# A change to a kernel

A Trainium2 kernel in raw Bass. Each change is traced through the code before it is run; then its result is given, and at the end why.

## The inputs

From the reference program:

~~~python
D_MODEL = 1024
BATCH = 1
SEQ = 512
DEPTH = 2
N_GROUPS = 4
GROUP = D_MODEL // N_GROUPS
CHUNK = 64
HGRN_HEADS = 4
GLA_HEADS = 4
GLA_KEY = GROUP // (2 * GLA_HEADS)
GLA_GATE_RANK = 16
GLA_GATE_NORM = 16.0
RWKV_HEADS = 4
RWKV_HEAD = GROUP // RWKV_HEADS
RWKV_DECAY_RANK = 64
RWKV_A_RANK = 64
RWKV_V_RANK = 32
RWKV_GATE_RANK = 160
RWKV_LNX_EPS = 64e-5
RET_HEADS = 4
RET_KEY = GROUP // RET_HEADS
ROPE_BASE = 10000.0
HGRN_COLS = (GROUP, GROUP, GROUP, GROUP)
GLA_COLS = (GLA_HEADS * GLA_KEY, GLA_HEADS * GLA_KEY, GROUP, GLA_GATE_RANK, GROUP)
RWKV_COLS = (GROUP, GROUP, GROUP, RWKV_DECAY_RANK, RWKV_A_RANK, RWKV_GATE_RANK)
RET_COLS = (GROUP, GROUP, GROUP, GROUP)
MIXER_COLS = (sum(HGRN_COLS), sum(GLA_COLS), sum(RWKV_COLS), sum(RET_COLS))
IN_COLS = sum(MIXER_COLS)
FFN_DENSE = 2816
N_EXPERTS = 8
TOP_K = 2
FFN_EXPERT = 1408
N_DENSE = (DEPTH + 1) // 2
N_MOE = DEPTH // 2
DN_ALPHA = (2.0 * DEPTH) ** 0.25
DN_BETA = (8.0 * DEPTH) ** -0.25
DEPTH_2 = 1
def setup_inputs(seed=0):
    out = dict(first_inputs(seed))
    for name, value in second_inputs(seed + 1).items():
        if name != "x":
            out[name + "_2"] = value
    return out
def setup_inputs(seed=0):
    import zlib
    import numpy as np
    out = dict(_drawn_inputs(seed))
    spreads = {}
    factors = {'hgrn_lb_logits': 2.89,
     'hgrn_norm_g': 21.505,
     'gla_gate_b': 3.937,
     'gla_norm_g': 18.705,
     'rwkv_w2': 3.565,
     'rwkv_a0': 3.14,
     'rwkv_k_k': 8.0,
     'rwkv_k_a': 5.276,
     'rwkv_r_k': 4.347,
     'rwkv_lnx_g': 28.781,
     'rwkv_lnx_b': 8.0,
     'rwkv_v0': 61.192,
     'conv_b_2': 2.984,
     'b_rg_2': 40.306,
     'b_ig_2': 22.272,
     'sinks_2': 4.179,
     'ffn2_post_g_2': 3.734,
     'rwkv_v1': 8.0,
     'rwkv_v2': 8.0}
    for name, (base, spread) in spreads.items():
        noise = np.random.default_rng([zlib.crc32(name.encode()), seed]).standard_normal(out[name].shape)
        drawn = base * np.exp(spread * noise) if base else spread * noise
        out[name] = jnp.asarray(drawn.astype(out[name].dtype))
    for name, factor in factors.items():
        out[name] = (out[name] * factor).astype(out[name].dtype)
    return out
~~~

## The kernel

This version passes the check below. Parts that the changes do not touch are left out, as marked.

~~~python
import numpy as np
import concourse.bass as bass
from concourse import mybir
F32 = mybir.dt.float32
I32 = mybir.dt.int32
U32 = mybir.dt.uint32
ACT = mybir.ActivationFunctionType
ALU = mybir.AluOpType
AX = mybir.AxisListType
P = 128
SEQ = 512
D = 1024
TT = SEQ // P
DT = D // P
HALF = 512
GROUP = 256
NHEAD = 4
HD = 64
LEVELS = 7
# ... lines 20 to 28 left out
HQ, HF, GQ, GK, RR, RK, RV, RWA, RG, RQ, RKK = 0, 2, 4, 5, 6, 8, 10, 12, 13, 15, 17
# ... lines 30 to 34 left out
IN_UNITS = [two_tiles(HQ), two_tiles(HF), [("T", 0, 0, 256)], [("T", 256, 0, 256)], two_tiles(GQ),
            [("T", 512, 0, 256)], [("T", 768, 0, 256)], two_tiles(RR), two_tiles(RK), two_tiles(RV),
            two_tiles(RWA), [("F", LOW, 0, 128)], two_tiles(RQ), two_tiles(RKK), [("T", 1024, 0, 256)], [("T", 1280, 0, 256)]]
# ... lines 38 to 42 left out
IN2_UNITS = [two_tiles(2 * i) for i in range(7)] + [[("T", 0, 0, 128)]]
# ... lines 44 to 85 left out
LVT = 0
DIAG = LEVELS
# ... lines 88 to 91 left out
RET_D, RET_Q, RET_K, RET_C = 0, 512, 512 + 2 * P, 512 + 4 * P
# ... lines 93 to 95 left out
        self.sem, self.base, self.sent = nc.alloc_semaphore(name), 0, 0
    def up(self, n=1, times=1):
        self.sent += n * times
        return self.sem, n
    def at(self, n):
        return self.sem, self.base + n
# ... lines 102 to 108 left out
    def link(self, ins):
        self(ins)
        self.wait()
class Kernel:
    def __init__(self, nc, ap):
        self.nc, self.ap, self.counts = nc, ap, {}
        base = (nc.sbuf_base + 31) // 32 * 32
        self.placed = 0
        def place(name, n, at=None, dt=F32):
# ... lines 118 to 146 left out
        self.PS = nc.alloc_psum_tensor("psum", [P, 8 * HALF], F32)
        self.MASK = self.B[:, 0:NCI * P].bitcast(I32)
        self.VF = self.B[:, NCI * P:NCI * P + 1024]
        self.SWAP = self.B[:, NCI * P + 1024:NCI * P + 1152]
        self.HSUM = self.B[:, NCI * P + 1152:NCI * P + 1280]
        self.GMASK = self.B[:, NCI * P + 1280:NCI * P + 1536]
    def sig(self, name):
        if name not in self.counts:
            self.counts[name] = Signal(self.nc, name)
        return self.counts[name]
    def close(self):
        for s in self.counts.values():
            s.base, s.sent = s.base + s.sent, 0
# ... lines 160 to 165 left out
    def bank(self, b, n=HALF):
        return self.PS[:, b * HALF:b * HALF + n]
    def first_units(self, gate, up, kind="ffn", n=2):
# ... lines 169 to 174 left out
    def stage_ffn(self, passes, gate_w, up_w, down_w):
# ... lines 176 to 182 left out
        G, N = passes * FU, passes * 2 * FU
# ... lines 184 to 332 left out
    def ft(self, i, n=1):
        return self.A[:, FT0 + i * SEQ:FT0 + (i + n) * SEQ]
    def tok(self, col, n=GROUP):
        return self.area(TOK0, TT, TOKW)[:, :, col:col + n]
# ... lines 337 to 350 left out
            def _(act):
                for n in ("gate_up_hi_ready", "down_hi_ready", "silu_done", "hidden_hi_ready", "scatter_matrix_ready", "tokens_hi_ready", "outputs_hi_ready"):
                    act.sem_inc(*self.sig("moe_" + n).up(8))
            @block.vector
            def _(dve):
                for n in ("gate_up_lo_ready", "down_lo_ready", "hidden_product_done", "hidden_lo_ready", "sum_done", "pick_ready", "part_sums_ready", "tokens_lo_ready", "outputs_lo_ready"):
                    dve.sem_inc(*self.sig("moe_" + n).up(8))
            @block.tensor
            def _(pe):
                for n in ("gate_up_products", "down_products", "pick_turned", "gathered", "scattered"):
                    pe.sem_inc(*self.sig("moe_" + n).up(8))
        self.close()
    def stage_to_feature(self, src, dst, scale=None, src_factor=None, split=None, ahead=None):
        nc, PS = self.nc, self.PS
        turned, moved, parts, read = self.sig("turned_to_feature"), self.sig("feature_tile_copied"), self.sig("feature_tile_split"), self.sig("source_scaled")
# ... lines 366 to 368 left out
            def _(sp):
                if ahead is not None:
                    ahead(sp)
            @block.tensor
            def _(pe):
                for k in range(DT):
                    for t in range(TT):
                        mm = nc.tensor.transpose(PS[:, k * HALF + t * P:k * HALF + (t + 1) * P], src[:, t, k * P:(k + 1) * P], ident)
                    mm.then_inc(*turned.up())
            @block.scalar
            def _(act):
                for k in range(DT):
                    act.wait_ge(*turned.at(k + 1))
                    if split is not None:
                        nc.scalar.activation(split[:, 0, k, :], self.bank(k), ACT.Copy, scale=1.0 if scale is None else scale(k)).then_inc(*parts.up())
                    elif k % 2 == 0:
                        nc.scalar.activation(dst[:, k, :], self.bank(k), ACT.Copy, scale=1.0 if scale is None else scale(k)).then_inc(*moved.up())
# ... lines 386 to 404 left out
        width, at = sum(n for _, n in pieces[p]), 0
# ... lines 406 to 494 left out
        self.stage_stream(w, pieces, units, HT0, copy_out, row=row)
# ... lines 496 to 498 left out
        step = self.sig("dve_steps")
# ... lines 500 to 527 left out
    def stage_gla_gates(self, l, g, x):
        nc, ap = self.nc, self.ap
        loaded, mm_done, x_ready, log_done, step = (self.sig(n) for n in (
# ... lines 531 to 533 left out
        astep = self.sig("act_steps")
        with nc.Block() as block:
            @block.sync
            def _(sp):
                sp.dma_start(w2, ap["gla_gate_w2"][l]).then_inc(*loaded.up(16))
            @block.tensor
            def _(pe):
                pe.wait_ge(*loaded.at(16))
                nc.tensor.matmul(self.bank(0), w2, self.ft(LOW)[GLR_ROW:GLR_ROW + 16, :], start=True, stop=True).then_inc(*mm_done.up())
# ... lines 543 to 554 left out
            def _(act):
                s = Steps(act, astep)
                act.wait_ge(*x_ready.at(1))
                s.link(nc.scalar.activation(g, x, ACT.Abs))
# ... lines 559 to 656 stand in the diff
        hpt = P // kd
        N = hpt * HD
        s_v = S.rearrange("p (n i) -> p n i", i=P)
        with nc.Block() as block:
            @block.tensor
            def _(pe):
                for c in range(TT - 1):
                    for j in range(T):
                        mm = nc.tensor.transpose(PS[:, c * HALF + j * P:c * HALF + (j + 1) * P], KD[:, j * SEQ + c * P:j * SEQ + (c + 1) * P], self.cf("ident"))
# ... lines 666 to 672 stand in the diff
                            j = h // hpt
                            mm = nc.tensor.matmul(self.bank(4 + c)[:, h * HD:(h + 1) * HD], Qc[:, j * SEQ + c * P:j * SEQ + (c + 1) * P],
                                                  Z[:, c - 1, h * HD:(h + 1) * HD], start=False, stop=True)
                    mm.then_inc(*out_mm.up())
                    if c == 0:
                        pe.wait_ge(*kt_ready.at(1))
                    if c < TT - 1:
                        for j in range(T):
                            mm = nc.tensor.matmul(self.bank(c)[:, j * N:(j + 1) * N], KT[:, c, j * P:(j + 1) * P], V[:, c, j * N:(j + 1) * N], start=True, stop=True)
                        mm.then_inc(*z_mm.up())
# ... lines 683 to 688 stand in the diff
                    dve.wait_ge(*z_mm.at(c + 1))
                    z = Z[:, c, :].rearrange("p (j n) -> p j n", n=N)
                    own = (self.HSUM if kd == HD else self.GMASK).unsqueeze(1).broadcast_to([P, T, N])
                    if c == 0:
                        nc.vector.tensor_tensor(z, self.bank(0, GROUP).rearrange("p (j n) -> p j n", n=N), own, ALU.mult).then_inc(*z_ready.up())
                    else:
                        dve.wait_ge(*z_ready.at(c))
                        for j in range(T):
                            a = slice(j * N, (j + 1) * N)
# ... lines 698 to 706 stand in the diff
    def stage_head_norm(self, O, SQ, gate, out, eps, center=False, gain=None, bias=None, bonus=None, silu_gate=True):
        nc, SM = self.nc, self.SM
        step, var_ready, root_ready, gate_ready = self.sig("dve_steps"), self.sig("head_variance_ready"), self.sig("head_root_ready"), self.sig("head_gate_ready")
        N = TT * NHEAD
# ... lines 711 to 740 left out
            def _(act):
                if silu_gate:
                    nc.scalar.activation(gate, gate, ACT.Silu).then_inc(*gate_ready.up())
                act.wait_ge(*var_ready.at(1))
                nc.scalar.activation(var, var, ACT.Sqrt).then_inc(*root_ready.up())
        self.close()
    def stage_retention_scores(self, S, Qc, KD, DEC, base):
        nc, ap, PS = self.nc, self.ap, self.PS
        loaded, step, asteps, swapped, rotated, mms, angles, trig = (self.sig(n) for n in (
# ... lines 750 to 753 left out
        tab = self.area(base + SEQ * 5, NRET)
# ... lines 755 to 761 left out
        with nc.Block() as block:
            @block.sync
            def _(sp):
                sp.dma_start(pos, ap["positions"][0].partition_broadcast(P)).then_inc(*loaded.up(16))
                sp.dma_start(tab, ap["ret_c"]).then_inc(*loaded.up(16))
            @block.tensor
            def _(pe):
# ... lines 769 to 772 left out
                pe.wait_ge(*rotated.at(1))
# ... lines 774 to 780 stand in the diff
                for i, x in enumerate((sn, cs)):
                    act.wait_ge(*angles.at(i + 1))
                    nc.scalar.activation(x, x, ACT.Sin).then_inc(*trig.up())
            @block.vector
            def _(dve):
                s = Steps(dve, step)
# ... lines 787 to 806 left out
                nc.vector.tensor_scalar(k, k, HD ** -0.5, None, ALU.mult).then_inc(*rotated.up())
                dve.wait_ge(*rotated.at(1))
                for j in range(2):
                    c3 = lambda x: x[:, j * SEQ:(j + 1) * SEQ].rearrange("p (c t) -> p c t", t=P)
                    tbl = lambda o: tab[:, o + j * P:o + (j + 1) * P].unsqueeze(1).broadcast_to([P, TT, P])
                    s(nc.vector.tensor_tensor(c3(Qc), c3(q), tbl(RET_Q), ALU.mult))
# ... lines 813 to 821 stand in the diff
    RW_M, RW_MAK, RW_MRB, RW_MRK = 8192, 10240, 12288, 14336
    RW_T, RW_U, RW_X, RW_PT = 16384, 18432, FT0, FT0 + 2048
    RW_SMALL = HT0 + DT * SEQ
    RW_Z = 20480
    RW_C, RW_LR, RW_KK, RW_G, RW_T1, RW_T2 = (TOK0 + 1024 * i for i in range(6))
    RW_O, RW_U0 = FT0 + 15 * SEQ, FT0 + 17 * SEQ
    def stage_rwkv_gates(self, l):
        nc, ap, PS = self.nc, self.ap, self.PS
        loaded, step, astep, shifted, lowrank, mms, gates, v_mm, v_cp, kk_sq, kk_sum, kk_root, root, cum_ready, exps = (self.sig(n) for n in (
            "rwkv_weights_loaded", "dve_steps", "act_steps", "rwkv_shifted", "rwkv_low_rank_ready", "rwkv_gate_products", "rwkv_gates_ready",
            "rwkv_value_products", "rwkv_value_step", "rwkv_kk_squares", "rwkv_kk_sums", "rwkv_kk_clamped", "rwkv_kk_norm", "decay_sums", "rwkv_decay_factors"))
        X = self.ft(RR, 9).rearrange("p (n t) -> p n t", t=SEQ)
        Dd = self.area(8192, 9, SEQ)
        r, k, v = self.ft(RR, 2), self.ft(RK, 2), self.ft(RV, 2)
        wa, g0, g1 = self.ft(RWA), self.ft(RG), self.ft(LOW)[0:32, :]
# ... lines 837 to 841 left out
        rst = self.area(self.RW_U, 1024)
        c, a, kk, gt, t1, t2 = (self.area(o, 1024) for o in (self.RW_C, self.RW_LR, self.RW_KK, self.RW_G, self.RW_T1, self.RW_T2))
        At, Bt, Rt, Kt = (self.area(o, 1024) for o in (self.RW_A, self.RW_B, self.RW_R, self.RW_K))
        DEC, MID = self.area(self.RW_SMALL, 8), self.area(self.RW_SMALL + 8, 8)
        two = lambda x: [x[:, j * SEQ:(j + 1) * SEQ] for j in range(2)]
        chunk = lambda x: x.rearrange("p (n s) -> p n s", s=P)
        with nc.Block() as block:
# ... lines 849 to 936 left out
            def _(pe):
# ... lines 938 to 946 left out
                mm.then_inc(*mms.up())
# ... lines 948 to 960 left out
        self.close()
# ... lines 962 to 968 stand in the diff
        pairs = [(Bt, Am, self.RW_M, STRICT), (Kt, Am, self.RW_MAK, STRICT), (Bt, Rm, self.RW_MRB, INCL), (Kt, Rm, self.RW_MRK, INCL)]
# ... lines 970 to 972 left out
        with nc.Block() as block:
            @block.gpsimd
            def _(pool):
                for i, o in enumerate((self.RW_M, self.RW_MAK, self.RW_MRB, self.RW_MRK)):
                    nc.gpsimd.memset(self.area(o, 2048), 0.0).then_inc(*cleared.up())
            @block.tensor
            def _(pe):
                def scores(i):
                    a, b, _, _ = pairs[i]
                    for c in range(TT):
                        for h in range(NHEAD):
                            col = (h // 2) * SEQ + c * P
# ... lines 985 to 1010 left out
            def _(dve):
                for x, src in ((Am, At), (Rm, Rt)):
                    for i in range(2):
                        own, other = slice(i * HD, (i + 1) * HD), slice((1 - i) * HD, (2 - i) * HD)
# ... lines 1015 to 1021 left out
                U = n3(self.area(self.RW_U, 2048))
# ... lines 1023 to 1026 left out
            def _(act):
                for i, (_, o) in enumerate(turns):
                    act.wait_ge(*turned.at(i + 1))
                    nc.scalar.activation(self.area(o, 1024), PS[:, 2048 + i % 2 * 1024:3072 + i % 2 * 1024], ACT.Copy).then_inc(*copied.up())
                act.wait_ge(*turned.at(5))
                nc.scalar.activation(bonus, PS[:, 2048:2064], ACT.Copy).then_inc(*copied.up())
        self.close()
    def stage_rwkv_solve(self):
        nc, PS = self.nc, self.PS
        x_mm, x_ready, t_mm, u_mm, t_ready, u_ready = (self.sig(n) for n in (
            "solve_nt_products", "solve_nt_ready", "solve_tnt_products", "solve_u_products", "solve_t_ready", "solve_u_ready"))
        M, T, U, X = (self.area(o, NHEAD, TT, P) for o in (self.RW_M, self.RW_T, self.RW_U, self.RW_X))
# ... lines 1039 to 1064 left out
            def _(act):
                for l in range(1, LEVELS):
                    for h in range(NHEAD):
                        act.wait_ge(*x_mm.at((l - 1) * NHEAD + h + 1))
                        nc.scalar.activation(X[:, h, :, :], b3(h), ACT.Copy).then_inc(*x_ready.up())
# ... lines 1070 to 1083 left out
    def stage_rwkv_scan(self):
        nc, PS = self.nc, self.PS
        pre_mm, y_ready, p_ready, u0_mm, u0_ready, sa_mm, sa_ready, z_mm, z_ready, o_mm, o_ready, step = (self.sig(n) for n in (
            "rwkv_precomputed", "rwkv_y_ready", "rwkv_p_ready", "rwkv_u0_products", "rwkv_u0_ready", "rwkv_sa_products", "rwkv_sa_ready",
            "state_products", "state_ready", "chunk_output_products", "chunk_output_ready", "dve_steps"))
        U = self.area(self.RW_U, NHEAD, TT, P)
        MAK, MRB, MRK = (self.area(o, NHEAD, TT, P) for o in (self.RW_MAK, self.RW_MRB, self.RW_MRK))
        AT, BT, KT, VT, Y, U0, O = (self.area(o, TT, GROUP) for o in (self.RW_AT, self.RW_BT, self.RW_KT, self.RW_VT, self.RW_T1, self.RW_U0, self.RW_O))
        PT, Rt = self.area(self.RW_PT, 1024), self.area(self.RW_R, 1024)
        DEC = self.area(self.RW_SMALL, 8)
        Z = self.area(self.RW_Z, 3, GROUP)
# ... lines 1095 to 1164 left out
            def _(act):
                act.wait_ge(*pre_mm.at(1))
                nc.scalar.activation(PT, PS[:, 1024:2048], ACT.Copy).then_inc(*p_ready.up())
                for c in range(TT):
                    act.wait_ge(*o_mm.at(c + 1))
                    nc.scalar.activation(O[:, c, :], self.bank(c, GROUP), ACT.Copy).then_inc(*o_ready.up())
# ... lines 1171 to 1180 left out
        loaded, var_ready, root_ready, step, normed = (self.sig(n) for n in ("gain_rows_loaded", "variance_ready", "root_ready", "dve_steps", "rows_normed"))
        with nc.Block() as block:
            @block.sync
            def _(sp):
                sp.dma_start(G, row_g.partition_broadcast(P)).then_inc(*loaded.up(16))
                sp.dma_start(Bb, row_b.partition_broadcast(P)).then_inc(*loaded.up(16))
# ... lines 1187 to 1205 left out
            def _(act):
                act.wait_ge(*var_ready.at(1))
                nc.scalar.activation(rs, rs, ACT.Sqrt).then_inc(*root_ready.up())
        self.close()
    def stage_router(self, router):
# ... lines 1211 to 1215 left out
        loaded, mms, centred, exped, step = (self.sig(n) for n in ("router_loaded", "router_products", "router_centred", "router_exped", "dve_steps"))
        bc = lambda x: x.broadcast_to([P, TT, 8])
        with nc.Block() as block:
            @block.sync
            def _(sp):
                sp.dma_start(rw, router.rearrange("(k p) e -> p k e", p=P)).then_inc(*loaded.up(16))
            @block.tensor
            def _(pe):
                pe.wait_ge(*loaded.at(16))
                for t in range(TT):
                    for k in range(DT):
                        mm = nc.tensor.matmul(self.PS[:, t * 8:(t + 1) * 8], self.HT[:, k, t * P:(t + 1) * P], rw[:, k, :], start=k == 0, stop=k == DT - 1)
                mm.then_inc(*mms.up())
# ... lines 1229 to 1255 left out
            def _(act):
                act.wait_ge(*centred.at(1))
                nc.scalar.activation(pr, lg, ACT.Exp).then_inc(*exped.up())
        self.close()
    def block_one(self):
        ap = self.ap
        Y = self.HT.rearrange("p k t -> p (k t)").rearrange("p (t d) -> p t d", d=D)
# ... lines 1263 to 1269 stand in the diff
        self.stage_load(pieces_in(0))
        self.stage_to_feature(self.H, None, split=self.XR)
        for l in range(2):
# ... lines 1273 to 1284 stand in the diff
            self.stage_head_norm(O, SQ, self.tok(1280), ygrp(3), LN_EPS, center=True)
# ... lines 1286 to 1289 left out
            self.stage_head_norm(self.area(self.RW_O, TT, GROUP), self.area(self.RW_T2, TT, GROUP), self.area(self.RW_G, TT, GROUP), ygrp(2), LNX_EPS,
# ... lines 1291 to 1310 left out
    def stage_slots(self, ahead):
        nc, H, HR, SM = self.nc, self.H, self.HR, self.SM
        sel, selc, tri, ones = self.area(SLOT_TMP, TT, 8), self.area(SLOT_TMP + 32, TT, 8), self.area(SLOT_TMP + 64, P), self.area(SLOT_TMP + 192, P)
# ... lines 1314 to 1320 stand in the diff
            def _(sp):
                sp.dma_start(self.IOTA, self.ap["slot_iota"].partition_broadcast(P)).then_inc(*iota_in.up(16))
                ahead(sp)
                sp.wait_ge(*iota_in.at(16))
            @block.scalar
            def _(act):
                nc.scalar.activation(HR[:, 0], H, ACT.Copy).then_inc(*rounded.up())
# ... lines 1328 to 1352 left out
            def _(pe):
                pe.wait_ge(*ready.at(1))
                flat = lambda x: x.rearrange("p t e -> p (t e)")
                nc.tensor.matmul(self.bank(0, 32), tri, flat(sel), start=True, stop=False)
                nc.tensor.matmul(self.bank(0, 32), ones, flat(selc), start=False, stop=True)
                nc.tensor.matmul(self.bank(1, 8), ones, tot, start=True, stop=True).then_inc(*mms.up())
        self.close()
    def stage_moe(self, gate_w, up_w, down_w):
        nc, H, HR, HID, TMP, XE, PSEL, PT, YE = self.nc, self.H, self.HR, self.HIDS, self.TMP, self.XE, self.PSEL, self.PT, self.YE
        GSPL, DSPL, GRAW, DRAW, SM = self.GSPL, self.DSPL, self.GRAW, self.DRAW, self.SM
        N, E, DU = CAP, N_EXPERTS, 2 * FU
# ... lines 1364 to 1366 left out
        g_mm, d_mm, halves = self.sig("moe_gate_up_products"), self.sig("moe_down_products"), self.sig("moe_part_sums_ready")
# ... lines 1368 to 1628 left out
            def _(sp):
                sp.dma_start(self.PAR[:, 0:64], ap["par2"]).then_inc(*loaded.up(16))
                sp.wait_ge(*loaded.at(16))
            @block.vector
            def _(dve):
                nc.vector.tensor_copy(self.X2, self.H).then_inc(*copied.up())
        self.close()
    def root_mean_square(self, dve, s, x, junk, ss, n, eps, var_ready, root_ready, factor=1.0):
# ... lines 1637 to 1644 left out
    def norm_factor(self, dve, s, ss, sums, var_ready, root_ready, nth, factor=1.0):
# ... lines 1646 to 1658 left out
        step, sums, var_ready, root_ready, factor_ready, normed = (self.sig(n) for n in (
            "dve_steps", "squares_summed", "variance_ready", "root_ready", "norm_factor_ready", "rows_normed"))
# ... lines 1661 to 1671 left out
            def _(dve):
                s = Steps(dve, step)
                self.norm_factor(dve, s, ss, sums, var_ready, root_ready, 1)
                dve.sem_inc(*factor_ready.up())
                for t in (0, 2):
                    s(nc.vector.tensor_scalar(H[:, t, :], X2[:, t, :], ss[:, t:t + 1], None, ALU.mult))
        self.close()
    def stage_post_norm(self, row, factor, last=False):
        nc, H, X2, out = self.nc, self.H, self.X2, self.ap["out"]
        ss, ss2, G, junk = self.SM[:, 64:68], self.SM[:, 68:72], self.area(0, D), self.area(4096, TT, D)
        step, sums, var_ready, root_ready, factor_ready, added, scaled, normed, loaded, stored = (self.sig(n) for n in (
            "dve_steps", "squares_summed", "variance_ready", "root_ready", "norm_factor_ready", "residual_added", "rows_scaled", "rows_normed", "gain_rows_loaded",
            "output_stored"))
        with nc.Block() as block:
            @block.sync
            def _(sp):
                sp.dma_start(G, row.partition_broadcast(P)).then_inc(*loaded.up(16))
                if last:
                    for t in range(TT):
                        sp.wait_ge(*added.at(t + 1))
                        sp.dma_start(out[0, t * P:(t + 1) * P, :], X2[:, t, :]).then_inc(*stored.up(16))
                    sp.wait_ge(*stored.at(16 * TT))
# ... lines 1694 to 1727 left out
    def stage_lru(self, YT, rl):
        nc, ap, PS = self.nc, self.ap, self.PS
        x, gate = (self.ft(i, 4).rearrange("p (j t) -> p j t", t=SEQ) for i in (L2X, L2G))
        xc, r, ig, th, u, h = (self.area(o, 4, SEQ) for o in (0, 2048, 4096, 6144, 8192, 12288))
        Wr, Wi = self.area(10240, 4, P), self.area(10752, 4, P)
# ... lines 1733 to 1739 stand in the diff
            def _(pool):
                for w in (Wr, Wi):
                    nc.gpsimd.memset(w, 0.0).then_inc(*zeroed.up())
            @block.sync
            def _(sp):
                sp.wait_ge(*zeroed.at(2))
                for w, name in ((Wr, "w_rg_2"), (Wi, "w_ig_2")):
                    src = ap[name][0].rearrange("(j b) i o -> b i j o", b=2)
                    for b in range(2):
                        a = slice(b * HD, (b + 1) * HD)
                        sp.dma_start(w[a, :, a], src[b]).then_inc(*loaded.up(16))
            @block.vector
            def _(dve):
# ... lines 1753 to 1755 left out
                for d in range(1, 4):
                    s.wait()
                    for j in range(4):
                        ins = nc.vector.scalar_tensor_tensor(xc[:, j, d:SEQ], x[:, j, 0:SEQ - d], col(CONV_W + 4 * (3 - d), j), xc[:, j, d:SEQ], ALU.mult, ALU.add)
# ... lines 1760 to 1814 left out
            def _(pe):
                pe.wait_ge(*loaded.at(64))
                for j in range(4):
                    pe.wait_ge(*conv_ready.at(j + 1))
                    nc.tensor.matmul(self.bank(2 * j), Wr[:, j, :], xc[:, j, :], start=True, stop=True)
                    nc.tensor.matmul(self.bank(2 * j + 1), Wi[:, j, :], xc[:, j, :], start=True, stop=True).then_inc(*mms.up())
# ... lines 1821 to 1826 left out
    def stage_attention(self, YT, ra):
        nc, ap, PS = self.nc, self.ap, self.PS
        q, k = self.ft(L2Q, 4), self.ft(L2K, 2)
        V = self.area(TOK0, TT, P)
        HG, NU = QH // 2, 2 * TT
        S = [self.area(14336 + 1024 * i, HG, 256) for i in range(2)]
        PT = [self.area(16384 + 1024 * i, HG * 256) for i in range(2)]
        MA, snk = self.area(18432, 256), self.area(18688, QH)
        mx, dn = ([self.area(o + HG * i, HG) for i in range(2)] for o in (18696, 18704))
# ... lines 1836 to 1842 stand in the diff
        turned_at = 3 * 1024
        with nc.Block() as block:
            @block.sync
            def _(sp):
                sp.dma_start(MA, ap["window"]).then_inc(*loaded.up(16))
                sp.dma_start(snk, ap["rows"][13, 0:QH].partition_broadcast(P)).then_inc(*loaded.up(16))
            @block.tensor
            def _(pe):
                def scores(u):
                    n, g = divmod(u, 2)
                    if u >= 3:
                        pe.wait_ge(*o_ready.at(u - 2))
# ... lines 1855 to 1902 left out
            def _(dve):
# ... lines 1904 to 1918 left out
                def normalise(u):
# ... lines 1920 to 1927 left out
                    src = sc(u)[:, 0:HG * HD].rearrange("p (r q e) -> p r q e", r=2, e=HD)
                    for r in range(2):
                        ins = nc.vector.tensor_tensor(o3[:, r], src[:, r], v(d)[:, r].unsqueeze(2).broadcast_to([P, 2, HD]), ALU.mult)
# ... lines 1931 to 1938 left out
                dve.wait_ge(*o_ready.at(NU))
                self.root_mean_square(dve, s, O, SQ, ra.unsqueeze(2), 512, RMS_EPS, var_ready, root_ready)
        self.close()
    def out_two(self, w, rl, ra):
        nc = self.nc
        def copy_out(engine, u, t, b):
            y, n = self.H[:, t, u[1]:u[1] + u[3]], u[3]
            step = self.sig("dve_steps")
            nc.vector.tensor_scalar(y, self.bank(b, n), rl[:, t:t + 1], None, ALU.mult).then_inc(*step.up())
            nc.vector.wait_ge(*step.at(step.sent))
            return nc.vector.scalar_tensor_tensor(y, self.bank(b)[:, n:2 * n], ra[:, t:t + 1], y, ALU.mult, ALU.add)
# ... lines 1950 to 1956 stand in the diff
                ahead(sp)
            @block.scalar
            def _(act):
                for k in range(DT):
                    nc.scalar.activation(XR[:, 0, k, :], x[:, k, :], ACT.Copy).then_inc(*rounded.up())
            @block.vector
            def _(dve):
                for k in range(DT):
                    dve.wait_ge(*rounded.at(k + 1))
                    nc.vector.tensor_tensor(XR[:, 1, k, :], x[:, k, :], XR[:, 0, k, :].bitcast(F32), ALU.subtract).then_inc(*rest.up())
        self.close()
    def block_two(self):
        ap, H, HT = self.ap, self.H, self.HT
        self.X2 = self.B[:, 0:TT * D].rearrange("p (t d) -> p t d", d=D)
        col = lambda base: (lambda k: self.PAR[:, base + k:base + k + 1])
# ... lines 1972 to 1983 left out
        self.stage_to_feature(H, None, scale=col(PRE_MIX), split=self.XR, ahead=self.first_pieces(ap["w_in_2"][0], IN2_PIECES, HT0))
# ... lines 1985 to 2038 left out
        src = {"lb0": g("hgrn_lb_logits")[0], "lb1": g("hgrn_lb_logits")[1], "gate_b": g("gla_gate_b")[l], "mu": g("rwkv_mu")[l],
               "w0": g("rwkv_w0")[l], "a0": g("rwkv_a0")[l], "k_k": g("rwkv_k_k")[l], "k_a": g("rwkv_k_a")[l],
               "r_k": g("rwkv_r_k")[l], "v0": g("rwkv_v0")[0]}
# ... lines 2042 to 2075 left out
~~~

## The check

Each version is built for the chip and then run in the instruction-level simulator with its race detector on. The run must end, and the outputs must be finite and agree with the reference within bounds. A version can fail by a data race, a semaphore race, a deadlock, NaN or inf, wrong values, a read of memory that it has not written, or a refusal by the build. The simulator fills memory that was never written with NaN and refuses most reads of bytes that still belong to an earlier tile.

## Change 1, to the kernel above

~~~diff
--- before.py
+++ after.py
@@ -559,98 +559,136 @@
                 s.link(nc.scalar.activation(g, g, ACT.Exp, scale=-1.0))
                 nc.scalar.activation(g, g, ACT.Ln, bias=1.0).then_inc(*log_done.up())
         self.close()
-    def stage_decay_scores(self, q, k, g, T, kd, S, Qc, KD, DEC, base):
+    def stage_decay_scores(self, q, k, g, V, T, kd, S, Qc, KD, DEC, VD, base):
         nc, PS = self.nc, self.PS
         W = T * SEQ
+        HW = W // 2
+        hpt = P // kd
+        NB = T * TT
         cum, rst = self.area(base, W), self.area(base + 1024, W)
         E = [self.area(base + 2048 + 1024 * i, W) for i in range(2)]
-        hpt = P // kd
-        Q = [self.area(o, hpt, W) for o in (base + 4096, 18432)]
+        Q = [self.area(base + 4096 + 1024 * i, hpt, HW) for i in range(2)]
         K = [self.area(base + 6144 + 1024 * i, W) for i in range(2)]
-        step, astep, diff, exps, qk, mms, taken, cleared, bare, sums = (self.sig(n) for n in (
+        prod, dg = self.area(19456, W), self.area(20480, TT * NHEAD)
+        step, astep, diff, exps, qk, mms, taken, cleared, sums, prod_ready, reset, dg_mm, dg_ready, vd_ready = (self.sig(n) for n in (
             "dve_steps", "act_steps", "decay_difference", "decay_factor", "decayed_qk_ready", "score_products", "scores_taken", "scores_cleared",
-            "bare_queries_ready", "decay_sums"))
-        chunks = cum.rearrange("p (n s) -> p n s", s=P)
-        LAST = LEVELS + 1
+            "decay_sums", "bare_products_ready", "resets_ready", "diagonal_sums", "diagonal_ready", "diagonal_values_ready"))
+        chunks = lambda x: x.rearrange("p (n s) -> p n s", s=P)
+        halves = lambda x, h: x.rearrange("p (m u s) -> p m u s", u=2, s=h)
+        packed = lambda x, h: x.rearrange("p (m s) -> p m s", s=h)
+        own = self.HSUM[:, 0:P:HD] if kd == HD else self.GMASK[:, 0:GROUP:HD]
+        pbank = lambda l: (l % 2) * 1024
         with nc.Block() as block:
             @block.gpsimd
             def _(pool):
+                def difference(l):
+                    if l >= 2:
+                        pool.wait_ge(*qk.at(l - 1))
+                    h = 1 << l
+                    c = halves(cum, h)
+                    at = c[:, :, 0, h - 1:h].broadcast_to([P, W // (2 * h), h])
+                    nc.gpsimd.tensor_tensor(packed(E[l % 2][:, 0:HW], h), c[:, :, 1, :], at, ALU.subtract).then_inc(*diff.up())
+                    if l > 0:
+                        nc.gpsimd.tensor_tensor(packed(E[l % 2][:, HW:W], h), at, c[:, :, 0, :], ALU.subtract).then_inc(*diff.up())
+                nc.gpsimd.memset(rst, 1.0).then_inc(*reset.up())
+                pool.wait_ge(*reset.at(1))
+                nc.gpsimd.memset(chunks(rst)[:, :, 0:1], 0.0).then_inc(*reset.up())
                 nc.gpsimd.memset(Q[0], 0.0).then_inc(*cleared.up())
                 pool.wait_ge(*sums.at(1))
-                for l in range(LEVELS + 1):
-                    if l >= 2:
-                        pool.wait_ge(*qk.at(l - 1))
-                    h, at = (1 << l, (1 << l) - 1) if l < LEVELS else (P // 2, P - 1)
-                    v = "p (n s) -> p n s"
-                    c = cum.rearrange(v, s=2 * h)
-                    nc.gpsimd.tensor_tensor(E[l % 2].rearrange(v, s=2 * h), c, c[:, :, at:at + 1].broadcast_to([P, W // (2 * h), 2 * h]),
-                                            ALU.subtract).then_inc(*diff.up())
-                    if l < 2:
-                        nc.gpsimd.memset((Q[1], S)[l], 0.0).then_inc(*cleared.up())
+                difference(0)
+                nc.gpsimd.memset(Q[1], 0.0).then_inc(*cleared.up())
+                nc.gpsimd.memset(K[1], 0.0).then_inc(*cleared.up())
+                difference(1)
+                nc.gpsimd.memset(S, 0.0).then_inc(*cleared.up())
+                nc.gpsimd.memset(K[0], 0.0).then_inc(*cleared.up())
+                difference(2)
+                nc.gpsimd.tensor_tensor(prod, q, k, ALU.mult).then_inc(*prod_ready.up())
+                for l in range(3, LEVELS):
+                    difference(l)
+                pool.wait_ge(*qk.at(LEVELS - 1))
+                c = chunks(cum)
+                nc.gpsimd.tensor_tensor(chunks(E[LEVELS % 2]), c[:, :, P - 1:P].broadcast_to([P, NB, P]), c, ALU.subtract).then_inc(*diff.up())
+                pool.wait_ge(*dg_ready.at(1))
+                d3 = dg.rearrange("p (t h) -> p t h", h=NHEAD)
+                for t in range(TT):
+                    nc.gpsimd.tensor_tensor(VD[:, t, :].rearrange("p (h e) -> p h e", e=HD), V[:, t, :].rearrange("p (h e) -> p h e", e=HD),
+                                            d3[:, t, :].unsqueeze(2).broadcast_to([P, NHEAD, HD]), ALU.mult).then_inc(*vd_ready.up())
             @block.vector
             def _(dve):
                 s = Steps(dve, step)
-                s.link(nc.vector.memset(rst, 1.0))
-                s.link(nc.vector.memset(rst.rearrange("p (n s) -> p n s", s=P)[:, :, 0:1], 0.0))
+                dve.wait_ge(*reset.at(2))
                 nc.vector.tensor_tensor_scan(cum, rst, g, 0.0, ALU.mult, ALU.add).then_inc(*sums.up())
                 def take(l):
+                    h = 1 << l
                     dve.wait_ge(*mms.at(l + 1))
                     if l >= 1:
                         dve.wait_ge(*taken.at(l))
                     else:
-                        dve.wait_ge(*cleared.at(3))
-                    m = self.MASK[:, (LVT + l) * P:(LVT + l + 1) * P] if l < LEVELS else self.MASK[:, DIAG * P:(DIAG + 1) * P]
-                    nc.vector.copy_predicated(S.rearrange("p (n i) -> p n i", i=P), m.unsqueeze(1).broadcast_to([P, 16, P]),
-                                              PS[:, (l % 2) * 2048:(l % 2) * 2048 + 2048].rearrange("p (n i) -> p n i", i=P)).then_inc(*taken.up())
+                        dve.wait_ge(*cleared.at(4))
+                    v = lambda x: x.rearrange("p n (b s) -> p n b s", s=h)
+                    out = S.rearrange("p (n b u s) -> p n b u s", b=64 // h, u=2, s=h)[:, :, :, 1, :]
+                    m = self.MASK[:, (LVT + l) * P:(LVT + l + 1) * P].rearrange("p (b u s) -> p b u s", u=2, s=h)[:, :, 1, :]
+                    src = PS[:, pbank(l):pbank(l) + 1024].rearrange("p (n b s) -> p n b s", n=16, s=h)
+                    nc.vector.copy_predicated(out, m.unsqueeze(1).broadcast_to([P, 16, 64 // h, h]), src).then_inc(*taken.up())
                 for l in range(LEVELS):
+                    h = 1 << l
                     dve.wait_ge(*exps.at(l + 1))
                     if l >= 2:
                         dve.wait_ge(*mms.at(l - 1))
                     else:
-                        dve.wait_ge(*cleared.at(l + 1))
+                        dve.wait_ge(*cleared.at((1, 3)[l]))
+                    if l == 2:
+                        dve.wait_ge(*cleared.at(5))
                     for i in range(hpt):
                         r = slice(i * kd, (i + 1) * kd)
-                        s(nc.vector.tensor_tensor(Q[l % 2][r, i, :], q[r, :], E[l % 2][r, :], ALU.mult))
-                    nc.vector.tensor_tensor(K[l % 2], k, E[l % 2], ALU.mult).then_inc(*qk.up())
-                    if l >= 1:
+                        ins = nc.vector.tensor_tensor(packed(Q[l % 2][r, i, :], h), halves(q[r, :], h)[:, :, 1, :], packed(E[l % 2][r, 0:HW], h), ALU.mult)
+                        if l > 0 or i < hpt - 1:
+                            s(ins)
+                        else:
+                            ins.then_inc(*qk.up())
+                    if l > 0:
+                        nc.vector.tensor_tensor(halves(K[l % 2], h)[:, :, 0, :], halves(k, h)[:, :, 0, :], packed(E[l % 2][:, HW:W], h), ALU.mult).then_inc(*qk.up())
                         take(l - 1)
+                dve.wait_ge(*exps.at(LEVELS + 1))
+                s(nc.vector.tensor_tensor(Qc, q, rst, ALU.mult))
                 take(LEVELS - 1)
-                dve.wait_ge(*exps.at(LEVELS + 1))
+                dve.wait_ge(*exps.at(LEVELS + 2))
                 s(nc.vector.tensor_tensor(KD, k, E[LEVELS % 2], ALU.mult))
-                dve.wait_ge(*exps.at(LEVELS + 2))
-                s(nc.vector.tensor_tensor(Qc, q, rst, ALU.mult))
-                take(LEVELS)
             @block.scalar
             def _(act):
                 s = Steps(act, astep)
-                for l in range(LEVELS + 1):
-                    act.wait_ge(*diff.at(l + 1))
-                    s.link(nc.scalar.activation(E[l % 2], E[l % 2], ACT.Abs))
-                    nc.scalar.activation(E[l % 2], E[l % 2], ACT.Exp, scale=-1.0).then_inc(*exps.up())
-                act.wait_ge(*mms.at(LEVELS - 1))
-                for i in range(hpt):
-                    r = slice(i * kd, (i + 1) * kd)
-                    nc.scalar.activation(Q[LEVELS % 2][r, i, :], q[r, :], ACT.Copy).then_inc(*bare.up())
-                nc.scalar.activation(DEC.rearrange("p (n s) -> p n s", s=1), chunks[:, :, P - 1:P], ACT.Exp).then_inc(*astep.up())
+                for l in range(LEVELS):
+                    act.wait_ge(*diff.at(2 * l + 1))
+                    n = HW if l == 0 else W
+                    nc.scalar.activation(E[l % 2][:, 0:n], E[l % 2][:, 0:n], ACT.Exp).then_inc(*exps.up())
+                nc.scalar.activation(DEC.rearrange("p (n s) -> p n s", s=1), chunks(cum)[:, :, P - 1:P], ACT.Exp).then_inc(*astep.up())
                 nc.scalar.activation(rst, cum, ACT.Exp).then_inc(*exps.up())
+                act.wait_ge(*dg_mm.at(1))
+                nc.scalar.activation(dg, PS[:, 2048:2048 + TT * NHEAD], ACT.Copy).then_inc(*dg_ready.up())
+                act.wait_ge(*diff.at(2 * LEVELS))
+                nc.scalar.activation(E[LEVELS % 2], E[LEVELS % 2], ACT.Exp).then_inc(*exps.up())
             @block.tensor
             def _(pe):
-                for l in range(LEVELS + 1):
-                    b = K[l % 2] if l < LEVELS else k
-                    if l < LEVELS:
-                        pe.wait_ge(*qk.at(l + 1))
-                    else:
-                        pe.wait_ge(*bare.at(hpt))
+                for l in range(LEVELS):
+                    b = K[l % 2] if l > 0 else k
+                    pe.wait_ge(*qk.at(l + 1))
                     if l >= 2:
                         pe.wait_ge(*taken.at(l - 1))
                     for c in range(TT):
-                        for h in range(NHEAD):
-                            col = (h // hpt) * SEQ + c * P
-                            o = (l % 2) * 2048 + (h * TT + c) * P
-                            mm = nc.tensor.matmul(PS[:, o:o + P], b[:, col:col + P], Q[l % 2][:, h % hpt, col:col + P], start=True, stop=True)
+                        for j in range(T):
+                            o = pbank(l) + (c * NHEAD + j * hpt) * 64
+                            mm = nc.tensor.matmul(PS[:, o:o + hpt * 64], b[:, j * SEQ + c * P:j * SEQ + (c + 1) * P],
+                                                  Q[l % 2][:, :, (j * TT + c) * 64:(j * TT + c + 1) * 64], start=True, stop=True)
                     mm.then_inc(*mms.up())
-        self.close()
-    def stage_state(self, S, Qc, KD, DEC, V, T, kd, O, KT, Z):
+                    if l == 3:
+                        pe.wait_ge(*prod_ready.at(1))
+                        for c in range(TT):
+                            for j in range(T):
+                                o = 2048 + c * NHEAD + j * hpt
+                                mm = nc.tensor.matmul(PS[:, o:o + hpt], prod[:, j * SEQ + c * P:j * SEQ + (c + 1) * P], own, start=True, stop=True)
+                        mm.then_inc(*dg_mm.up())
+        self.close()
+    def stage_state(self, S, Qc, KD, DEC, V, T, kd, O, KT, Z, VD=None):
         nc, PS = self.nc, self.PS
         turned, kt_ready, out_mm, z_mm, z_ready, o_ready, step = (self.sig(n) for n in (
             "key_turned", "key_token_major_ready", "chunk_output_products", "state_products", "state_ready", "chunk_output_ready", "dve_steps"))
@@ -666,7 +704,7 @@
                 mm.then_inc(*turned.up())
                 for c in range(TT):
                     for h in range(NHEAD):
-                        mm = nc.tensor.matmul(self.bank(4 + c)[:, h * HD:(h + 1) * HD], s_v[:, h * TT + c, :], V[:, c, h * HD:(h + 1) * HD], start=True, stop=c == 0)
+                        mm = nc.tensor.matmul(self.bank(4 + c)[:, h * HD:(h + 1) * HD], s_v[:, c * NHEAD + h, :], V[:, c, h * HD:(h + 1) * HD], start=True, stop=c == 0)
                         if c > 0:
                             if h == 0:
                                 pe.wait_ge(*z_ready.at(c))
@@ -683,6 +721,9 @@
             @block.vector
             def _(dve):
                 s = Steps(dve, step)
+                def output(c):
+                    dve.wait_ge(*out_mm.at(c + 1))
+                    nc.vector.tensor_tensor(O[:, c, :], self.bank(4 + c, GROUP), VD[:, c, :], ALU.add).then_inc(*o_ready.up())
                 dve.wait_ge(*turned.at(1))
                 nc.vector.tensor_copy(KT[:, 0:TT - 1, :], PS[:, 0:(TT - 1) * HALF].rearrange("p (c n) -> p c n", n=HALF)[:, :, 0:T * P]).then_inc(*kt_ready.up())
                 for c in range(TT - 1):
@@ -698,9 +739,13 @@
                             s(nc.vector.scalar_tensor_tensor(Z[:, c, a], Z[:, c - 1, a], DEC[:, j * TT + c:j * TT + c + 1], self.bank(c)[:, a], ALU.mult, ALU.add))
                         s.wait()
                         nc.vector.tensor_tensor(z, z, own, ALU.mult).then_inc(*z_ready.up())
-            @block.scalar
-            def _(act):
-                for c in range(TT):
+                    if VD is not None:
+                        output(c)
+                if VD is not None:
+                    output(TT - 1)
+            @block.scalar
+            def _(act):
+                for c in range(TT if VD is None else 0):
                     act.wait_ge(*out_mm.at(c + 1))
                     nc.scalar.activation(O[:, c, :], self.bank(4 + c, GROUP), ACT.Copy).then_inc(*o_ready.up())
         self.close()
@@ -774,7 +819,7 @@
                 for c in range(TT):
                     for h in range(NHEAD):
                         r, col = (h % 2) * HD, (h // 2) * SEQ + c * P
-                        mm = nc.tensor.matmul(self.bank(4 + h)[:, c * P:(c + 1) * P], k[r:r + HD, col:col + P], q[r:r + HD, col:col + P], start=True, stop=True)
+                        mm = nc.tensor.matmul(self.bank(4 + c)[:, h * P:(h + 1) * P], k[r:r + HD, col:col + P], q[r:r + HD, col:col + P], start=True, stop=True)
                 mm.then_inc(*mms.up())
             @block.scalar
             def _(act):
@@ -813,9 +858,8 @@
                     s(nc.vector.tensor_tensor(c3(KD), c3(k), tbl(RET_K), ALU.mult))
                     s(nc.vector.tensor_copy(DEC[:, j * TT:(j + 1) * TT], tab[:, RET_C + j:RET_C + j + 1].broadcast_to([P, TT])))
                 dve.wait_ge(*mms.at(1))
-                h3 = lambda x: x.rearrange("p (h c i) -> p h c i", c=TT, i=P)
-                s(nc.vector.tensor_tensor(h3(S), h3(PS[:, 4 * HALF:8 * HALF]),
-                                          tab[:, RET_D:RET_D + HALF].rearrange("p (h i) -> p h i", i=P).unsqueeze(2).broadcast_to([P, NHEAD, TT, P]), ALU.mult))
+                s(nc.vector.tensor_tensor(S.rearrange("p (c n) -> p c n", c=TT), PS[:, 4 * HALF:8 * HALF].rearrange("p (c n) -> p c n", c=TT),
+                                          tab[:, RET_D:RET_D + HALF].unsqueeze(1).broadcast_to([P, TT, HALF]), ALU.mult))
         self.close()
     RW_A, RW_B, RW_R, RW_K = 0, 1024, 2048, 3072
     RW_AT, RW_BT, RW_KT, RW_VT = 4096, 5120, 6144, 7168
@@ -962,7 +1006,7 @@
     def stage_rwkv_scores(self, l):
         nc, PS = self.nc, self.PS
         heads_ready, mms, taken, turned, copied, step, cleared = (self.sig(n) for n in (
-            "rwkv_heads_apart", "score_products", "scores_taken", "rwkv_turned", "rwkv_token_major_ready", "dve_steps", "scores_cleared"))
+            "rwkv_heads_apart", "score_products", "scores_taken", "turned_to_feature", "rwkv_token_major_ready", "dve_steps", "scores_cleared"))
         At, Bt, Rt, Kt = (self.area(o, 1024) for o in (self.RW_A, self.RW_B, self.RW_R, self.RW_K))
         v, r = self.ft(RV, 2), self.ft(RR, 2)
         Am, Rm = self.area(self.RW_T1, 2, 1024), self.area(self.RW_C, 2, 1024)
@@ -1263,7 +1307,7 @@
         S = self.area(8192, 2048)
         Qc, KD, KT = self.area(10240, 1024), self.area(11264, 1024), self.area(12288, 1024)
         DEC, Z, O, kf = self.area(13312, 8), self.area(13320, 3, GROUP), self.area(14336, TT, GROUP), self.area(15360, 1024)
-        SQ, g1, x1 = self.area(16384, TT, GROUP), self.area(17408, SEQ), self.area(17920, SEQ)
+        SQ, g1, x1, VD = self.area(16384, TT, GROUP), self.area(17408, SEQ), self.area(17920, SEQ), self.area(18432, TT, GROUP)
         ygrp = lambda m: Y[:, :, m * GROUP:(m + 1) * GROUP]
         row = lambda i: self.area(FT0 - 1024 + i * GROUP, GROUP)
         pieces_in = lambda l: self.first_pieces(ap["w_in"][l], IN_PIECES, HT0)
@@ -1273,12 +1317,12 @@
             rows = ap["rows"]
             self.project(ap["w_in"][l], IN_PIECES, IN_UNITS, rows[l * 5 + 4], self.ft, self.tok)
             self.stage_hgrn_gates(l, kf)
-            self.stage_decay_scores(self.ft(HQ, 2), kf, self.ft(HF, 2), 2, HD, S, Qc, KD, DEC, 0)
-            self.stage_state(S, Qc, KD, DEC, self.tok(0), 2, HD, O, KT.rearrange("p (c n) -> p c n", n=GROUP), Z)
+            self.stage_decay_scores(self.ft(HQ, 2), kf, self.ft(HF, 2), self.tok(0), 2, HD, S, Qc, KD, DEC, VD, 0)
+            self.stage_state(S, Qc, KD, DEC, self.tok(0), 2, HD, O, KT.rearrange("p (c n) -> p c n", n=GROUP), Z, VD)
             self.stage_head_norm(O, SQ, self.tok(256), ygrp(0), RMS_EPS, gain=row(0))
             self.stage_gla_gates(l, g1, x1)
-            self.stage_decay_scores(self.ft(GQ), self.ft(GK), g1, 1, 32, S, Qc[:, 0:SEQ], KD[:, 0:SEQ], DEC[:, 0:4], 0)
-            self.stage_state(S, Qc, KD, DEC, self.tok(512), 1, 32, O, KT[:, 0:SEQ].rearrange("p (c n) -> p c n", n=P), Z)
+            self.stage_decay_scores(self.ft(GQ), self.ft(GK), g1, self.tok(512), 1, 32, S, Qc[:, 0:SEQ], KD[:, 0:SEQ], DEC[:, 0:4], VD, 0)
+            self.stage_state(S, Qc, KD, DEC, self.tok(512), 1, 32, O, KT[:, 0:SEQ].rearrange("p (c n) -> p c n", n=P), Z, VD)
             self.stage_head_norm(O, SQ, self.tok(768), ygrp(1), RMS_EPS, gain=row(1))
             self.stage_retention_scores(S, Qc, KD, DEC, 0)
             self.stage_state(S, Qc, KD, DEC, self.tok(1024), 2, HD, O, KT.rearrange("p (c n) -> p c n", n=GROUP), Z)
@@ -1314,7 +1358,7 @@
         tot, mx, nb = self.area(SLOT_TMP + 320, 8), self.area(SLOT_TMP + 328, 1), self.area(SLOT_TMP + 329, 1)
         gates = SM[:, 0:32].rearrange("p (t e) -> p t e", e=8)
         SVW = self.SVW
-        step, rounded, ready, mms, iota_in = (self.sig(n) for n in ("dve_steps", "tokens_rounded", "slot_inputs_ready", "slot_products", "slot_iota_loaded"))
+        step, rounded, ready, mms, iota_in = (self.sig(n) for n in ("dve_steps", "feature_tile_split", "slot_inputs_ready", "slot_products", "slot_iota_loaded"))
         FAR = -4096.0
         with nc.Block() as block:
             @block.sync
@@ -1733,7 +1777,7 @@
         ls, l1, ones = self.area(11264, 4), self.area(11268, 4), self.area(11272, 1)
         zeroed, loaded, step, astep, conv_ready, mms, gates, lam_ready, logits, th_ready, var_ready, root_ready, gelu_ready, sq_ready, sum_mm = (self.sig(n) for n in (
             "lru_weights_zeroed", "mixer_tables_loaded", "dve_steps", "act_steps", "lru_conv_ready", "lru_gate_products", "lru_gates_ready",
-            "lru_lambda_ready", "lru_log_a_ready", "lru_tanh_ready", "lru_square_ready", "root_ready", "lru_gelu_ready", "lru_squares_ready", "lru_square_sums"))
+            "lru_lambda_ready", "lru_log_a_ready", "lru_tanh_ready", "variance_ready", "root_ready", "lru_gelu_ready", "lru_squares_ready", "lru_square_sums"))
         col = lambda base, j: self.PAR[:, base + j:base + j + 1]
         with nc.Block() as block:
             @block.gpsimd
@@ -1836,7 +1880,7 @@
         O, SQ = self.area(18944, TT, 512), self.area(12288, TT, 512)
         loaded, step, mms, p_in, p_out, turned, pt_ready, o_mm, o_ready, var_ready, root_ready, y_mm, y_ready = (self.sig(n) for n in (
             "mixer_tables_loaded", "dve_steps", "score_products", "softmax_centred", "softmax_exped", "probabilities_turned", "probabilities_ready",
-            "chunk_output_products", "chunk_output_ready", "variance_ready", "root_ready", "attention_turned", "attention_feature_ready"))
+            "chunk_output_products", "chunk_output_ready", "variance_ready", "root_ready", "turned_to_feature", "feature_tile_copied"))
         slot = lambda h: 2 * (h % 2) + h // 2
         w0 = lambda u: P if u < 2 else 0
         sc = lambda u: PS[:, 1024 * (u % 3):1024 * (u % 3) + 1024]
@@ -1950,7 +1994,7 @@
         self.stage_stream(w, OUT_PIECES, OUT_UNITS, FT0, copy_out, parts=2, engines=1)
     def stage_split(self, x, ahead):
         nc, XR = self.nc, self.XR
-        rounded, rest = self.sig("x_rounded"), self.sig("x_rest_ready")
+        rounded, rest = self.sig("feature_tile_split"), self.sig("feature_tile_copied")
         with nc.Block() as block:
             @block.sync
             def _(sp):
~~~

### Trace

1. Hunks in order.
 - `stage_decay_scores`: half-width `Q` at 4096 and 5120; `prod` at 19456; `dg` at 20480; packed `E`; `pbank(l)` is banks 0-1 or 2-3; diagonal sums in bank 4; new semaphores `reset`, `prod_ready`, `dg_mm`, `dg_ready`, `vd_ready`; S order becomes `c * NHEAD + h`.
 - `stage_state`: reads S in the new order; with VD, the Vector engine adds VD while evacuating banks 4-7.
 - `stage_retention_scores`: score matmuls go to `self.bank(4 + c)[:, h * P:(h + 1) * P]`; the read becomes c-major.
 - `stage_rwkv_scores`, slots, LRU, attention, split: semaphore names reused.
 - `block_one`: VD at 18432..19456, passed for HGRN and GLA.

2. Sizes. With T=2, kd=64: W=1024, HW=512, hpt=2, so Q[i] is 2*512=1024 words. With T=1, kd=32: W=512, HW=256, hpt=4, again 1024. The ranges 4096..5120, 5120..6144, 6144..7168, 7168..8192 and S at 8192..10240 are disjoint. `prod` ends at 20480 and VD ends at 19456, where `prod` starts. `dg` takes 20480..20496. FT0 is in a left-out line, so the gain rows at `FT0 - 1024` cannot be placed exactly; RW_Z already occupies 20480..21248 in the same arena. Nothing printed shows an overlap.

3. Does packing keep token positions? `halves(q, h)[:, :, 1, :]` takes tokens 2hm+h+s to packed mh+s, so each 128-token chunk becomes 64 columns. The matmul reads `(j * TT + c) * 64`, which is half of j*512+c*128. Output starts at `(c * NHEAD + j * hpt) * 64`: HGRN c=0,j=1 gives 128; GLA c=3 gives 768..1024. No matmul crosses a 512-word bank. The source has 16 groups of 64; S has 16 groups of 128, with u=1 selected; the mask is sliced alike. At l=0 the free shape is 16,64,1; at l=3 it is 16,8,8; at l=6 it is 16,1,64. All agree. The moving operand is [P, hpt, 64] against a flat output of equal count; no printed line contradicts this form.

4. Signs. The old factor was exp(-|cum-at|). The new one is exp(c_upper-at) and exp(at-c_lower). With nonpositive log decays, which `DEC = Exp(cum[last])` as a decay factor requires, both arguments are at most zero and the values match. At l=0 the lower factor is exp(0), so using raw `k` is exact. The final `c_last-cum` gives the KD factor.

5. Is a never-written K or Q element read? Pool clears in order Q0, Q1, K1, S, K0, making `cleared` 1..5. Vector waits 1 at l=0, 3 at l=1, and 5 at l=2. Level 0 does not use K[0]. Level 3 writes only lower halves of K[1] for h=8; remaining elements are zero or finite level-1 data, which the mask excludes. Closed by `dve.wait_ge(*cleared.at(5))`.

6. E reuse and counts. `difference(0)` adds one and each later level two: 1, 3, 5, ... 13. ACT waits `2 * l + 1`; the tail difference makes 14, matching `2 * LEVELS`. `difference(2)` waits qk 1, after level 0 consumed E[0]. The last difference writes E[1] after qk 6, meaning level 5 finished. Exps are 1..7, then rst makes 8 and the final E makes 9. Qc waits 8 and KD waits 9. `rst` is overwritten only after diff 13, which follows `sums`, so the scan has read it.

7. PE/Vector handshake. Level 2 on PE waits qk 3 and taken 1; take(0) runs in Vector level 1 after qk 2. Level 6 waits qk 7 and taken 5. Vector level 2 waits mms 1 before rewriting Q[0]. While PE writes banks 0-1, Vector reads banks 2-3, and conversely. No cycle. The diagonal part waits `prod_ready` at l=3; Pool issues `prod` after difference(2), which needs only qk 1. ACT waits `dg_mm`, and Pool then waits `dg_ready`. Pool's tail difference comes before that wait, so ACT's diff 14 is reachable.

8. Diagonal values. `HSUM[:, 0:P:HD]` gives two head columns, `GMASK[:, 0:GROUP:HD]` four. Output column `c * NHEAD + j * hpt + i` is read as `(t h)`. S starts zero and no level writes the diagonal, so VD supplies it once. `dg` and V are in SBUF, legal for Pool. Bank 4 is written once and read by ACT after `dg_mm`.

9. `stage_state`. PE c=0 writes bank 4 and then the state product; Vector waits z_mm 1, makes z_ready 1, then `output(0)` waits out_mm 1. For c=1 PE writes bank 5 while Vector reads bank 4. The last `output(3)` waits out_mm 4. For retention VD is None and ACT copies as before. S index `c * NHEAD + h` matches both producers. No cycle appears.

10. Retention values. Head h of chunk c lands at bank 4+c, column h*128. The multiply reads (c,n) against the 512-word RET_D table repeated over c. Indices agree, and the Vector read waits `mms.at(1)`.

11. Retention banks. The operands are `k[r:r + HD, ...]`, `q[r:r + HD, ...]` with `r = (h % 2) * HD`. Before, bank 4+h held one head only: banks 4 and 6 got rows 0-63, banks 5 and 7 rows 64-127. Now the first trip is:
 - c=0,h=0: rows 0-63, bank 4, columns 0..127;
 - c=0,h=1: rows 64-127, bank 4, columns 128..255;
 - c=0,h=2: rows 0-63, bank 4; h=3: rows 64-127, bank 4.
 The middle trip c=2 repeats this in bank 6, the last c=3 in bank 7. Each output covers all 128 partitions, hence all four quadrants.

12. Does anything separate h=0 from h=1? The loop has no wait; the only increment is `mm.then_inc(*mms.up())` after both loops. The Trainium skill (PSUM page) says different row tiles may not access one PSUM bank at the same time, that the ISA does not restrict it, and that such writes into one bank and quadrant raise the collision error at four or more fp32 columns; here there are 128. Its TensorE page says matmuls in distinct row groups run concurrently, with starts about 4 ns apart. In-order completion therefore does not separate the writes, and disjoint columns do not help. Attention's `slot = lambda h: 2 * (h % 2) + h // 2` gathers equal-parity heads into one 512-word half, consistent with keeping row halves in separate banks. The suspicion stays open as a PSUM bank conflict.

13. Renamed semaphores. In each printed stage the new name appears once in its tuple: `turned_to_feature` with `rwkv_token_major_ready`; `variance_ready` beside `root_ready` in LRU; `feature_tile_split` and `feature_tile_copied` in split. `close()` moves bases between blocks. No collision shows.

14. Weighing. The decay rewrite, VD path and renames close on printed waits. The one fault is the retention score loop, where two row tiles write one bank back to back with nothing ordering them. It does not depend on data. What remains uncertain is whether the check models conflicts between two matmuls of one engine. The forecast is a PSUM bank conflict at the first retention chunk, bank 4, heads 0 and 1.

Verdict before the run: it fails with a data race (chance of passing: 42 in 100).

### Result

The version failed with a data race.

~~~text
PsumBankConflict: PSUM bank conflict (core 0): PE WRITE(psum) and the earlier PE WRITE(psum) both use PSUM bank 4, partitions 0-31, and nothing orders them: the earlier instruction is PE instruction #1240 and engine PE is only synchronized with PE instructions through #1239. PSUM collision: two Tensor Engine matmuls from different row tiles (stationary operands at SBUF partitions 0 and 64, tiling mode 64x128) write the same PSUM bank quadrant (partitions 0-127 and 0-127) without ordering. The PE array runs different row tiles of one tiling mode concurrently; on trn2 this is NRT error 1004 (PSUM_COLLISION) at 4 or more fp32 columns per matmul and silently wrong sums at 1-2 columns.
Prior Instruction I-2312 :  PE Matmult wait:S[rotary_ready]>=1 out=[dt.float32@psum_set+2048:[[4096, 128], [1, 128]]] in=[dt.float32@arena_54_set+30720:[[44672, 64], [1, 128]], dt.float32@arena_54_set+31744:[[44672, 64], [1, 128]]] start_tensor_calc=True stop_tensor_calc=True tile_size=(64, 128) tile_position=(0, 0) 
Current Instruction I-2313 :  PE Matmult out=[dt.float32@psum_set+2176:[[4096, 128], [1, 128]]] in=[dt.float32@arena_54_set+2889728:[[44672, 64], [1, 128]], dt.float32@arena_54_set+2890752:[[44672, 64], [1, 128]]] start_tensor_calc=True stop_tensor_calc=True tile_size=(64, 128) tile_position=(64, 0) 
~~~

## Trying a fix

Steps 11, 12 and 14 found this fault: I-2312 (c=0, h=0, stationary partition 0, `psum_set+2048`) and I-2313 (h=1, partition 64, `psum_set+2176`) share bank 4. Each head needs its own bank again; only `S` must stay c-major, so the evacuation can permute.

~~~diff
--- before.py
+++ after.py
@@ -820,5 +820,5 @@
                     for h in range(NHEAD):
                         r, col = (h % 2) * HD, (h // 2) * SEQ + c * P
-                        mm = nc.tensor.matmul(self.bank(4 + c)[:, h * P:(h + 1) * P], k[r:r + HD, col:col + P], q[r:r + HD, col:col + P], start=True, stop=True)
+                        mm = nc.tensor.matmul(self.bank(4 + h)[:, c * P:(c + 1) * P], k[r:r + HD, col:col + P], q[r:r + HD, col:col + P], start=True, stop=True)
                 mm.then_inc(*mms.up())
             @block.scalar
@@ -859,6 +859,6 @@
                     s(nc.vector.tensor_copy(DEC[:, j * TT:(j + 1) * TT], tab[:, RET_C + j:RET_C + j + 1].broadcast_to([P, TT])))
                 dve.wait_ge(*mms.at(1))
-                s(nc.vector.tensor_tensor(S.rearrange("p (c n) -> p c n", c=TT), PS[:, 4 * HALF:8 * HALF].rearrange("p (c n) -> p c n", c=TT),
-                                          tab[:, RET_D:RET_D + HALF].unsqueeze(1).broadcast_to([P, TT, HALF]), ALU.mult))
+                s(nc.vector.tensor_tensor(S.rearrange("p (c h i) -> p h c i", h=NHEAD, i=P), PS[:, 4 * HALF:8 * HALF].rearrange("p (h c i) -> p h c i", c=TT, i=P),
+                                          tab[:, RET_D:RET_D + HALF].rearrange("p (h i) -> p h i", i=P).unsqueeze(2).broadcast_to([P, NHEAD, TT, P]), ALU.mult))
         self.close()
     RW_A, RW_B, RW_R, RW_K = 0, 1024, 2048, 3072
~~~

Banks 4 and 6 now take only rows 0-63, banks 5 and 7 only rows 64-127, so no bank mixes row tiles. The multiply walks (h, c, i) and writes `c * NHEAD + h`, the order `stage_state` reads. Counts and space stay unchanged. The new risk is the permuted output pattern; faults in later stages, such as the reused semaphore names, may have been hidden. Both look small. Chance of passing: 86 in 100.

The patched version passed the check.

The pass confirms that one row tile per bank clears the conflict and that the permuted multiply gives right values; the patched version was not run on a chip. The patch cures the fault without added order. It gives up the chunk-major PSUM layout. "Each head needs its own bank again" is too strict: heads of equal parity use the same row tile and could share a bank.

## Why change 1 failed

The deciding rule is that different row tiles of one tiling mode may not write one PSUM bank and quadrant at the same time. It comes from the message and from the Trainium skill's PSUM page, which measured error 1004 at four or more fp32 columns per matmul; here there are 128. By that rule the same collision would be met on a chip, though this kernel was not run on one.

Before the change, `self.bank(4 + h)[:, c * P:(c + 1) * P]` gave each bank one head, and so one row tile, although nothing else ordered the matmuls.

The trace in hindsight. The forecast of the trace was right. Steps 11 and 12 decided it.

Step 8 says "Bank 4 is written once"; the diagonal sums take 8 matmuls there for HGRN and 4 for GLA, all before the one `dg_mm` increment, so its conclusion holds.

Step 2 rested on a left-out FT0, and step 4 took the sign of the decays from the meaning of `DEC`, with the gate lines left out.

The result settles the doubt in step 14: the checker does model conflicts between two matmuls of one engine. The patched version keeps the decay rewrite, the VD path and the renamed semaphores, and its pass settles those for the simulator.

To carry over. When a change remaps matmul outputs across PSUM banks, list for each bank the start partitions of the stationary operands that write it; unordered writes from different row tiles of one tiling mode into one bank and quadrant collide even at disjoint columns.
